# A hybrid transformer block: FFN, attention with mLSTM mixer, FFN

A Trainium2 kernel in Tile, and a series of changes to it. Each change is traced through the code, then its result is given.

The kernel runs 512 tokens of width 1024 through a gated FFN, a mixer that joins grouped attention with an mLSTM branch, and a second FFN. In the products with weights each fp32 operand is split into a high and a low F32R part, and three matmuls per product accumulate in one of eight PSUM banks of tag `pp`. Weights arrive by DMA on the sync queue, are split by ScalarE and VectorE in `load_w`, and rotate through tagged slots. The attention loop projects the next head while it finishes the previous one: `exchange` and `turn` for head `h - 1` stand between the `qk_proj` calls of head `h`, and `values` stands after the last of them. Tile derives every semaphore from the reads and writes of the tiles, and a tag's slot passes on once all accesses of its earlier tile are done.

## The inputs

The reference program's inputs, by name, type and shape:

~~~text
x: float32 [1, 512, 1024]
ffn1_pre_g: float32 [1, 1024]
ffn1_w_gate: float32 [1, 1024, 2816]
ffn1_w_up: float32 [1, 1024, 2816]
ffn1_w_down: float32 [1, 2816, 1024]
ffn1_post_g: float32 [1, 1024]
mix_pre_g: float32 [1, 1024]
w_in: float32 [1, 1024, 10760]
conv_w: float32 [1, 4, 2048]
conv_b: float32 [1, 2048]
mlstm_i_bias: float32 [1, 4]
mlstm_f_bias: float32 [1, 4]
mlstm_head_g: float32 [1, 1024]
w_att_branch: float32 [1, 512, 1024]
w_mlstm_branch: float32 [1, 1024, 1024]
w_out: float32 [1, 1024, 1024]
mix_post_g: float32 [1, 1024]
ffn2_pre_g: float32 [1, 1024]
ffn2_w_gate: float32 [1, 1024, 2816]
ffn2_w_up: float32 [1, 1024, 2816]
ffn2_w_down: float32 [1, 2816, 1024]
ffn2_post_g: float32 [1, 1024]
~~~

## The kernel

This version passes the check below.

~~~python
from contextlib import ExitStack, nullcontext
import numpy as np
import concourse.bass as bass
import concourse.tile as tile
from concourse import mybir
from concourse.masks import make_identity
from concourse._compat import with_exitstack
F32 = mybir.dt.float32
F32R = mybir.dt.float32r
BF16 = mybir.dt.bfloat16
AF = mybir.ActivationFunctionType
ALU = mybir.AluOpType
P = 128
T = 512
NT = T // P
D = 1024
KD = D // P
FF = 2816
NF = FF // P
EPS = 1e-6
NEG = -1.0e30
HEADS = 4
DH = 128
MH = 4
MDH = 256
KEEP = 4
WMAX = 1024
EARLY = 2
WARM = 28
FLUSH = ((0, 2), (1, 0))
@with_exitstack
def tile_hybrid_block(ctx: ExitStack, tc: tile.TileContext, a: dict):
    nc = tc.nc
    const = ctx.enter_context(tc.tile_pool(name="const", bufs=1))
    wpool = ctx.enter_context(tc.tile_pool(name="wpool", bufs=1))
    act = ctx.enter_context(tc.tile_pool(name="act", bufs=1))
    small = ctx.enter_context(tc.tile_pool(name="small", bufs=4))
    psum = ctx.enter_context(tc.tile_pool(name="psum", bufs=8, space=bass.MemoryType.PSUM))
    def bank(name):
        return psum.tile([P, 512], F32, tag="pp", name=name)
    def pair(name):
        return [bank(f"{name}_{b}") for b in range(2)]
    warm = act.tile([P, 512], BF16, tag="tmp", bufs=1, name="warm")[:, 0:256]
    nc.vector.memset(warm, 0.0)
    wbank = bank("warm")
    for i in range(WARM):
        nc.tensor.matmul(wbank[:, 0:256], lhsT=warm[:, 0:P], rhs=warm, start=True, stop=True)
    ident = const.tile([P, P], F32, name="ident")
    make_identity(nc, ident)
    nhalf = const.tile([P, 4], F32, name="nhalf")
    nc.vector.memset(nhalf, -0.5)
    def load_w(src, name, n=1024, after=()):
        wf = wpool.tile([P, WMAX], F32, tag="wf", bufs=3, name=f"wf_{name}")[:, :n]
        nc.sync.dma_start(wf, src)
        with ExitStack() as st:
            for i in after:
                st.enter_context(tc.issue_after(i))
            wh = wpool.tile([P, WMAX], F32R, tag="wh", bufs=5, name=f"wh_{name}")[:, :n]
            nc.scalar.copy(wh, wf)
            wl = wpool.tile([P, WMAX], F32R, tag="wl", bufs=5, name=f"wl_{name}")[:, :n]
            nc.vector.tensor_tensor(wl, wf, wh.bitcast(F32), op=ALU.subtract)
        return wh, wl
    def gain(src, name, eng=None):
        g = act.tile([P, D], F32, tag="gain", bufs=2, name=f"g_{name}")
        (eng or nc.gpsimd).dma_start(g, src.partition_broadcast(P))
        return g
    def rsqrt(v, n, name):
        r = small.tile([P, n], F32, tag="r", name=f"r_{name}")
        nc.gpsimd.tensor_tensor(r, v, nhalf[:, :n], op=ALU.pow)
        return r
    BANKS = (slice(0, 512), slice(512, 1024))
    def square(src, ss, b, name, half=False):
        junk = act.tile([P, 512], BF16, tag="junk", bufs=1, name=f"jk_{name}{b}")
        nc.scalar.activation(junk, src, AF.Square, scale=(2 if half else 1) * D ** -0.5, accum_out=ss[:, b:b + 1])
    def mean_rsqrt(ss, name, half=False):
        v = small.tile([P, 1], F32, tag="v", name=f"v_{name}")
        nc.vector.scalar_tensor_tensor(v, ss[:, 0:1], (4 if half else 1) * EPS, ss[:, 1:2], op0=ALU.add, op1=ALU.add)
        return rsqrt(v, 1, name)
    xs = [const.tile([P, D], F32, name=f"x{t}") for t in range(NT)]
    def scratch(name, *where):
        pool, tag = where
        return pool.tile([P, D], F32, tag=tag, bufs=1, name=name)
    def prenorm(t, g, where, name):
        h = scratch(f"h_{name}{t}", *where)
        ss = small.tile([P, 2], F32, tag="ss", name=f"ss_{name}{t}")
        for b, c in enumerate(BANKS):
            square(xs[t][:, c], ss, b, f"{name}{t}")
        r = mean_rsqrt(ss, f"{name}{t}")
        for c in BANKS:
            nc.vector.tensor_tensor(h[:, c], xs[t][:, c], g[:, c], op=ALU.mult)
        nc.vector.tensor_scalar(h[:, BANKS[0]], h[:, BANKS[0]], r, None, op0=ALU.mult)
        nc.scalar.mul(h[:, BANKS[1]], h[:, BANKS[1]], r)
        return h
    def prenorm_first(t, g, where, after=None):
        h = scratch(f"h_f1{t}", *where)
        ss = small.tile([P, 2], F32, tag="ss", name=f"s1_{t}")[:, 0:1]
        with tc.issue_after(after) if after else nullcontext():
            nc.scalar.activation(h, xs[t], AF.Square, scale=D ** -0.5, accum_out=ss)
        nc.vector.tensor_scalar(ss, ss, EPS, None, op0=ALU.add)
        r = rsqrt(ss, 1, f"f1{t}")
        for c in BANKS:
            nc.vector.scalar_tensor_tensor(h[:, c], xs[t][:, c], r, g[:, c], op0=ALU.mult, op1=ALU.mult)
        return h
    def turn_norm(t, h, hTh, hTl, name):
        pt = pair(f"pt_{name}{t}")
        dst = slice(t * P, (t + 1) * P)
        for b in range(2):
            for k in range(4):
                nc.tensor.transpose(pt[b][:, k * P:(k + 1) * P], h[:, (4 * b + k) * P:(4 * b + k + 1) * P], ident)
            ks = slice(4 * b, 4 * b + 4)
            src = pt[b].rearrange("p (k c) -> p k c", c=P)
            last = nc.scalar.copy(hTh[:, ks, dst], src)
            low = nc.vector.tensor_tensor(hTl[:, ks, dst], src, hTh[:, ks, dst].bitcast(F32), op=ALU.subtract)
        return last.ins, low.ins
    class PostNorm:
        def __init__(self, t, g, where, name, half=False):
            self.t, self.g, self.name, self.half = t, g, f"p{name}{t}", half
            self.fg = scratch(f"fg_{name}{t}", *where)
            self.ss = small.tile([P, 2], F32, tag="sp", name=f"sp_{name}{t}")
        def bank(self, acc, b):
            square(acc[b], self.ss, b, self.name, self.half)
            if b:
                r = mean_rsqrt(self.ss, self.name, self.half)
            nc.vector.tensor_tensor(self.fg[:, BANKS[b]], acc[b], self.g[:, BANKS[b]], op=ALU.mult)
            if not b:
                return
            x = xs[self.t]
            for c in BANKS:
                nc.vector.scalar_tensor_tensor(x[:, c], self.fg[:, c], r, x[:, c], op0=ALU.mult, op1=ALU.add)
    def ws(out, w, nk, xh, xl, tok=slice(0, T)):
        wh, wl = w
        terms = [(wh, x, k) for k in range(nk) for x in (xh, xl)] + [(wl, xh, k) for k in range(nk)]
        for n, (wt, x, k) in enumerate(terms):
            nc.tensor.matmul(out, lhsT=wt[:, k * P:(k + 1) * P], rhs=x[:, k, tok], start=n == 0,
                             stop=n == len(terms) - 1)
    def by_halves(groups, hTh, hTl, todo):
        for hf in range(2):
            tok = slice(hf * T // 2, (hf + 1) * T // 2)
            for n, (outs, ws_) in enumerate(groups):
                for i, (w, x) in enumerate(((0, hTh), (0, hTl), (1, hTh))):
                    for b in range(2):
                        for k in range(KD):
                            nc.tensor.matmul(outs[b][:, tok], lhsT=ws_[b][w][:, k * P:(k + 1) * P], rhs=x[:, k, tok],
                                             start=i + k + hf == 0, stop=hf == 1 and i == 2 and k == KD - 1,
                                             skip_group_check=True)
                    if hf == 0 and (n, i) in FLUSH:
                        flush(todo)
    def new_hT(name):
        hTh = act.tile([P, KD, T], F32R, tag="hTh", name=f"hTh_{name}")
        hTl = act.tile([P, KD, T], F32R, tag="hTl", name=f"hTl_{name}")
        return hTh, hTl
    def down(pool, n, chunk_src, get_x, post, finish, todo, name):
        pins = []
        accs = [None] * NT
        held = []
        for kk in range(n):
            xh, xl = get_x(kk)
            wh, wl = load_w(chunk_src(kk), f"{name}d{kk}")
            if kk < n - KEEP:
                for t in range(NT):
                    if kk == 0:
                        accs[t] = pair(f"acc_{name}{t}")
                    for b in range(2):
                        step(accs[t][b], xh, xl, wh, wl, t, b, kk == 0, False)
            else:
                held.append((xh, xl, wh, wl))
        for t in range(NT):
            pn = post(t)
            for b in range(2):
                for i, (xh, xl, wh, wl) in enumerate(held):
                    step(accs[t][b], xh, xl, wh, wl, t, b, False, i == len(held) - 1)
                if b and t >= 2:
                    pins.extend(flush(todo) or ())
                pn.bank(accs[t], b)
            finish(t)
        return pins[2:]
    def step(out, xh, xl, wh, wl, t, b, first, last):
        tk = slice(t * P, (t + 1) * P)
        cs = slice(b * 512, (b + 1) * 512)
        nc.tensor.matmul(out, lhsT=xh[:, tk], rhs=wh[:, cs], start=first, stop=False)
        nc.tensor.matmul(out, lhsT=xl[:, tk], rhs=wh[:, cs], start=False, stop=False)
        nc.tensor.matmul(out, lhsT=xh[:, tk], rhs=wl[:, cs], start=False, stop=last)
    def flush(todo):
        return todo.pop(0)() if todo else None
    def ffn(pool, todo, first_w, hT, wgu, wd, post, finish, name, later=None, pins=()):
        hTh, hTl = hT
        aT = pool.tile([P, NF, T], F32, name=f"aT_{name}")
        def close(f, pg):
            s = pool.tile([P, T], F32, tag="s", bufs=2, name=f"s_{name}{f}")
            nc.scalar.activation(s, pg[0], AF.Silu)
            nc.vector.tensor_tensor(aT[:, f, :], pg[1], s, op=ALU.mult)
        early = []
        for f in range(EARLY):
            wg, wu = first_w if first_w and f == 0 else [load_w(wgu[f, b], f"{name}gu{f}{b}", after=pins if f + b else ()) for b in range(2)]
            early.append((wg, wu, pair(f"pg_{name}{f}")))
        by_halves([(pg, (wg, wu)) for wg, wu, pg in early], hTh, hTl, todo)
        for f in range(EARLY):
            close(f, early[f][2])
        if later:
            later()
        for f in range(EARLY, NF):
            wg = load_w(wgu[f, 0], f"{name}g{f}")
            wu = load_w(wgu[f, 1], f"{name}u{f}")
            pg = pair(f"pg_{name}{f}")
            ws(pg[0], wg, KD, hTh, hTl)
            ws(pg[1], wu, KD, hTh, hTl)
            close(f, pg)
        def get_x(kk):
            ah = pool.tile([P, T], F32R, tag="ah", bufs=5, name=f"ah_{name}{kk}")
            al = pool.tile([P, T], F32R, tag="al", bufs=5, name=f"al_{name}{kk}")
            nc.scalar.copy(ah, aT[:, kk, :])
            nc.vector.tensor_tensor(al, aT[:, kk, :], ah.bitcast(F32), op=ALU.subtract)
            return ah, al
        return down(pool, NF, lambda kk: wd[kk], get_x, post, finish, todo, name)
    with tc.tile_pool(name="ffn_a", bufs=1) as fa:
        hbuf = [(act, "h"), (fa, "h2")]
        tbuf = [(act, "tmp"), (fa, "tmp2")]
        def load_x(t):
            nc.sync.dma_start(xs[t], a["x"][t * P:(t + 1) * P, :])
        load_x(0)
        g_pre = gain(a["ffn1_pre_g"], "f1pre", eng=nc.sync)
        load_x(1)
        hT1 = new_hT("f1")
        for t in range(2):
            h = prenorm_first(t, g_pre, (hbuf + tbuf)[t])
            pins = turn_norm(t, h, *hT1, "f1")
            turned = pins[0]
        first_w = [load_w(a["wgu1"][0, b], f"agu0{b}", after=pins if b else ()) for b in range(2)]
        todo = []
        for t in range(2, NT):
            load_x(t)
        for t in range(2, NT):
            h = prenorm_first(t, g_pre, (hbuf + tbuf)[t], turned)
            todo.append(lambda t=t, h=h: turn_norm(t, h, *hT1, "f1"))
        gains = []
        def load_gains():
            gains.append(gain(a["ffn1_post_g"], "f1post"))
            gains.append(gain(a["mix_pre_g"], "mpre"))
        hT = []
        def post1(t):
            if t == 2:
                hT.extend(new_hT("mx"))
            return PostNorm(t, gains[0], tbuf[t % 2], "f1", True)
        def finish1(t):
            h = prenorm(t, gains[1], hbuf[t % 2], "mx")
            todo.append(lambda: turn_norm(t, h, *hT, "mx"))
        pins = ffn(fa, todo, first_w, hT1, a["wgu1"], a["wd1"], post1, finish1, "a", load_gains)
    hTh, hTl = hT
    mctx = ExitStack()
    mix = mctx.enter_context(tc.tile_pool(name="mix", bufs=1))
    atth = mix.tile([P, HEADS, T], F32R, name="atth")
    attl = mix.tile([P, HEADS, T], F32R, name="attl")
    cw = mix.tile([P, 16, 5], F32, name="cw")
    nc.gpsimd.dma_start(cw, a["convwb"])
    actx = ExitStack()
    ap_ = actx.enter_context(tc.tile_pool(name="attn", bufs=1))
    ropeC = ap_.tile([32, 1, T], F32, name="ropeC")
    ropeS = ap_.tile([32, 1, T], F32, name="ropeS")
    nc.gpsimd.dma_start(ropeC, a["ropeC"])
    nc.gpsimd.dma_start(ropeS, a["ropeS"])
    masks = ap_.tile([P, 512], BF16, name="masks")
    nc.gpsimd.dma_start(masks, a["masks"])
    perm = ap_.tile([P, 72], F32, name="perm")
    nc.gpsimd.dma_start(perm, a["perm"])
    by4, by32, mod4, div32 = perm[:, 0:32], perm[:, 32:64], perm[:, 64:68], perm[:, 68:72]
    gb = mix.tile([4, 2], F32, name="gb")
    nc.gpsimd.dma_start(gb, a["gbias"])
    SWAP = [(i + 16) % 32 for i in range(32)]
    def qk_evac(h, g, pq):
        q = ap_.tile([P, 2, T], F32, tag="qk", bufs=4, name=f"qk_{h}{g}")
        for b in range(2):
            nc.scalar.copy(q[:, b, :], pq[b])
        for b in range(2):
            sw = act.tile([32, T], F32, tag="h", bufs=1, name=f"sw_{h}{g}{b}")
            nc.vector.stream_shuffle(sw, q[0:32, b, :], SWAP)
            nc.vector.tensor_tensor(q[0:32, b, :], q[0:32, b, :], ropeC[:, 0, :], op=ALU.mult)
            nc.vector.tensor_tensor(sw, sw, ropeS[:, 0, :], op=ALU.mult)
            nc.vector.tensor_tensor(q[0:32, b, :], q[0:32, b, :], sw, op=ALU.add)
        return q
    qk_of = {}
    def qk_proj(h, g):
        w = [load_w(a["wqk"][h, g, b], f"qk{h}{g}{b}") for b in range(2)]
        pq = pair(f"pq{h}{g}")
        for b in range(2):
            ws(pq[b], w[b], KD, hTh, hTl)
        qk_of[h, g] = qk_evac(h, g, pq)
    def xs_step(out, k, tk, wh, wl, cs, first, last):
        nc.tensor.matmul(out, lhsT=hTh[:, k, tk], rhs=wh[:, cs], start=first, stop=False, skip_group_check=True)
        nc.tensor.matmul(out, lhsT=hTl[:, k, tk], rhs=wh[:, cs], start=False, stop=False, skip_group_check=True)
        nc.tensor.matmul(out, lhsT=hTh[:, k, tk], rhs=wl[:, cs], start=False, stop=last, skip_group_check=True)
    v0 = ap_.tile([P, NT, 512], F32, name="v0")
    def v0_proj():
        pv = [bank(f"pv0{j}") for j in range(NT)]
        for c in range(4):
            wh, wl = load_w(a["wv0"][c], f"v0{c}")
            for j in range(NT):
                for k2 in range(2):
                    k = 2 * c + k2
                    xs_step(pv[j], k, slice(j * P, (j + 1) * P), wh, wl,
                            slice(k2 * 512, (k2 + 1) * 512), k == 0, k == KD - 1)
        for j in range(NT):
            nc.scalar.copy(v0[:, j, :], pv[j])
    gts = mix.tile([P, NT, 8], F32, name="gts")
    def v12_proj(h):
        n = 264 if h == 0 else 256
        pv = [bank(f"pw{h}{i}") for i in range(4 if h == 0 else 2)]
        per = 3 if h == 0 else 4
        for k0 in range(0, KD, per):
            ks = min(per, KD - k0)
            src = a["wv12a"][:, k0 * n:(k0 + ks) * n] if h == 0 else a["wv12"][h - 1, k0 // 4]
            wh, wl = load_w(src, f"w{h}{k0}", ks * n)
            for j in range(NT):
                out = pv[j][:, 0:n] if h == 0 else pv[j // 2][:, (j % 2) * n:(j % 2 + 1) * n]
                for i in range(ks):
                    k = k0 + i
                    xs_step(out, k, slice(j, T, 4), wh, wl, slice(i * n, (i + 1) * n),
                            k == 0 and (h == 0 or j % 2 == 0), k == KD - 1)
        v = ap_.tile([P, NT, 256], F32, tag="v12", bufs=2, name=f"v12_{h}")
        if h == 0:
            for j in range(NT):
                nc.scalar.copy(v[:, j, :], pv[j][:, 0:256])
                nc.vector.tensor_copy(gts[:, j, :], pv[j][:, 256:264])
        else:
            for i in range(2):
                nc.scalar.copy(v[:, 2 * i:2 * i + 2, :].rearrange("p a b -> p (a b)"), pv[i])
        return v
    SC = DH ** -0.5
    def scores(h):
        q = [qk_of[h, g] for g in range(3)]
        ps0, ps1 = pair(f"ps0{h}"), pair(f"ps1{h}")
        for tb in range(NT):
            lo = 0 if tb else P
            nc.tensor.matmul(ps0[tb // 2][:, tb % 2 * 256 + lo:(tb % 2 + 1) * 256], lhsT=q[0][:, 0, tb * P:(tb + 1) * P],
                             rhs=q[0][:, 1, max(tb - 1, 0) * P:(tb + 1) * P], start=True, stop=True)
        for j in range(NT):
            for g in (1, 2):
                o = j % 2 * 256 + (g - 1) * P
                nc.tensor.matmul(ps1[j // 2][:, o:o + P], lhsT=q[g][:, 0, j::4], rhs=q[g][:, 1, j::4], start=True, stop=True)
        sm = ap_.tile([P, 8, 256], F32, tag="sm", bufs=1, name=f"sm{h}")
        val = small.tile([P, 2, 8], F32, tag="val", name=f"val{h}")
        nm = small.tile([P, 8], F32, tag="nm", name=f"nm{h}")
        for half, ps in enumerate((ps0, ps1)):
            for i in range(NT):
                lo = P if half == 0 and i == 0 else 0
                nc.vector.tensor_tensor_reduce(out=sm[:, 4 * half + i, lo:], in0=ps[i // 2][:, i % 2 * 256 + lo:(i % 2 + 1) * 256],
                                               in1=masks[:, half * 256 + lo:(half + 1) * 256], scale=1.0, scalar=NEG,
                                               op0=ALU.add, op1=ALU.max,
                                               accum_out=val[:, 0, 4 * half + i:4 * half + i + 1])
            hs = slice(4 * half, 4 * half + 4)
            nc.vector.tensor_scalar(nm[:, hs], val[:, 0, hs], -SC, None, op0=ALU.mult)
        for i in range(8):
            lo = P if i == 0 else 0
            nc.scalar.activation(sm[:, i, lo:], sm[:, i, lo:], AF.Exp, scale=SC, bias=nm[:, i:i + 1],
                                 accum_out=val[:, 1, i:i + 1])
        return sm, val
    def exchange(h, sm, val):
        ln = ap_.tile([P, 8, 32], F32, tag="ln", bufs=1, name=f"ln{h}")
        lc = ap_.tile([P, 2, 32, 4], F32, tag="lc", bufs=1, name=f"lc{h}")
        for v in range(2):
            nc.vector.tensor_tensor(ln[:, 4 * v:4 * v + 4, :], val[:, v, 0:4, None].broadcast_to([P, 4, 32]),
                                    by4[:, None, :].broadcast_to([P, 4, 32]), op=ALU.mult)
            nc.vector.tensor_tensor(lc[:, v, :, :], by32[:, :, None].broadcast_to([P, 32, 4]),
                                    val[:, v, None, 4:8].broadcast_to([P, 32, 4]), op=ALU.mult)
        pe = bank(f"pe{h}")
        for v in range(2):
            nc.tensor.matmul(pe[:, 8 * v:8 * v + 4], lhsT=lc[:, v].rearrange("p a b -> p (a b)"), rhs=div32,
                             start=True, stop=True)
            nc.tensor.matmul(pe[:, 8 * v + 4:8 * v + 8],
                             lhsT=ln[:, 4 * v:4 * v + 4].rearrange("p a b -> p (a b)"), rhs=mod4,
                             start=True, stop=True)
        om, ol = pe[:, 0:8], pe[:, 8:16]
        mm_ = small.tile([P, 8], F32, tag="mm", name=f"mm{h}")
        nc.vector.tensor_tensor(mm_, val[:, 0, :], om, op=ALU.max)
        ee = small.tile([P, 2, 8], F32, tag="ee", name=f"ee{h}")
        nc.vector.tensor_tensor(ee[:, 0, :], val[:, 0, :], mm_, op=ALU.subtract)
        nc.vector.tensor_tensor(ee[:, 1, :], om, mm_, op=ALU.subtract)
        nc.scalar.activation(ee, ee, AF.Exp, scale=SC)
        l = small.tile([P, 2, 8], F32, tag="l", name=f"l{h}")
        nc.vector.tensor_tensor(l[:, 0, :], ee[:, 0, :], val[:, 1, :], op=ALU.mult)
        nc.vector.tensor_tensor(l[:, 1, :], ee[:, 1, :], ol, op=ALU.mult)
        w = small.tile([P, 8], F32, tag="w", name=f"w{h}")
        nc.vector.tensor_tensor(w, l[:, 0, :], l[:, 1, :], op=ALU.add)
        nc.vector.reciprocal(w, w)
        nc.vector.tensor_tensor(w, w, ee[:, 0, :], op=ALU.mult)
        for i in range(8):
            lo = P if i == 0 else 0
            nc.vector.tensor_scalar(sm[:, i, lo:], sm[:, i, lo:], w[:, i:i + 1], None, op0=ALU.mult)
    def turn(h, sm):
        pT = ap_.tile([P, 16, P], F32, tag="pT", bufs=1, name=f"pT{h}")
        for half in range(2):
            for b in range(2):
                pt = bank(f"pt{h}{half}{b}")
                lo = P if half == 0 and b == 0 else 0
                for i in range(lo // P, 4):
                    nc.tensor.transpose(pt[:, i * P:(i + 1) * P],
                                        sm[:, 4 * half + 2 * b + i // 2, (i % 2) * P:(i % 2 + 1) * P], ident)
                o = 8 * half + 4 * b
                nc.scalar.copy(pT[:, o:o + 4, :].rearrange("p a b -> p (a b)")[:, lo:], pt[:, lo:])
        return pT
    def values(h, pT, v12):
        o = bank(f"o{h}")
        hc = slice(h * P, (h + 1) * P)
        for tb in range(NT):
            for b in ((0, 1) if tb else (1,)):
                nc.tensor.matmul(o[:, tb * P:(tb + 1) * P], lhsT=v0[:, tb - 1 + b, hc], rhs=pT[:, 2 * tb + b, :],
                                 start=tb == 0, stop=False, skip_group_check=True)
        for j in range(NT):
            for g in range(2):
                nc.tensor.matmul(o[:, j::4], lhsT=v12[:, j, g * P:(g + 1) * P], rhs=pT[:, 8 + 2 * j + g, :],
                                 start=False, stop=j == 3 and g == 1, skip_group_check=True)
        nc.scalar.copy(atth[:, h, :], o)
        nc.vector.tensor_tensor(attl[:, h, :], o, atth[:, h, :].bitcast(F32), op=ALU.subtract)
    def m_qk_proj(h, pi, between=None):
        pq = pair(f"pm{h}{pi}")
        w = [load_w(a["wmqk"][h, 2 * pi + b], f"mqk{h}{pi}{b}") for b in range(2)]
        ws(pq[0], w[0], KD, hTh, hTl)
        if between is not None:
            between()
        ws(pq[1], w[1], KD, hTh, hTl)
        return pq
    def m_qk_conv(h, pi, pq, qk):
        zz = act.tile([P, 2, T], F32, tag="h", bufs=1, name=f"z{h}{pi}")
        th = act.tile([P, 2, T], F32, tag="tmp", bufs=1, name=f"th{h}{pi}")
        for b in range(2):
            ct = (0 if pi == 0 else 8) + 2 * h + b
            z, src = zz[:, b, :], pq[b]
            nc.scalar.activation(z, src, AF.Identity, scale=cw[:, ct, 3:4], bias=cw[:, ct, 4:5])
            for s in (1, 2, 3):
                nc.vector.scalar_tensor_tensor(z[:, s:], src[:, :T - s], cw[:, ct, 3 - s:4 - s], z[:, s:],
                                               op0=ALU.mult, op1=ALU.add)
        nc.scalar.activation(th, zz, AF.Tanh, scale=0.5)
        nc.vector.scalar_tensor_tensor(zz, th, 1.0, zz, op0=ALU.add, op1=ALU.mult)
        hi, lo = (x[:, 2 * pi:2 * pi + 2, :] for x in qk)
        nc.scalar.copy(hi, zz)
        nc.vector.tensor_tensor(lo, zz, hi.bitcast(F32), op=ALU.subtract)
    pq0 = [pair(f"pq0{g}") for g in range(2)]
    w0 = [[load_w(a["wqk"][0, g, b], f"qk0{g}{b}", after=pins if g + b else ()) for b in range(2)] for g in range(2)]
    by_halves([(pq0[g], w0[g]) for g in range(2)], hTh, hTl, todo)
    for g in range(2):
        qk_of[0, g] = qk_evac(0, g, pq0[g])
    qk_proj(0, 2)
    v0_proj()
    v12 = v12_proj(0)
    sm, val = scores(0)
    ga = act.tile([4, 2, T], F32, tag="tmp", bufs=1, name="ga")
    gb4 = act.tile([4, 2, T], F32, tag="h", bufs=1, name="gb4")
    gc4 = act.tile([4, 2, T], F32, tag="gain", bufs=2, name="gc4")
    gi, lf = ga[:, 0, :], ga[:, 1, :]
    Fc, cc = gb4[:, 0, :], gb4[:, 1, :]
    ones4, Gm = gc4[:, 0, :], gc4[:, 1, :]
    selr = act.tile([4, D], F32R, tag="gain", bufs=2, name="selr")
    Gh = selr[:, 512:1024]
    Gl = mix.tile([4, T], F32R, name="Gl")
    cT = mix.tile([P, 32], F32, name="cT")
    def gates():
        pg = pair("pgate")
        for j in range(NT):
            for b in range(2):
                nc.tensor.transpose(pg[b][0:4, j::4], gts[:, j, 4 * b:4 * b + 4], ident)
        nc.scalar.activation(gi, pg[0][0:4, :], AF.Identity, bias=gb[:, 0:1])
        nc.scalar.activation(Gm, pg[1][0:4, :], AF.Identity, bias=gb[:, 1:2])
        nc.vector.scalar_tensor_tensor(lf, Gm, -1.0, Gm, op0=ALU.mult, op1=ALU.max)
        nc.scalar.activation(lf, lf, AF.Exp, scale=-1.0)
        nc.scalar.activation(lf, lf, AF.Ln, bias=1.0)
        nc.vector.scalar_tensor_tensor(lf, Gm, 0.0, lf, op0=ALU.min, op1=ALU.subtract)
        nc.vector.memset(ones4, 1.0)
        nc.vector.tensor_tensor_scan(Fc, ones4, lf, 0.0, op0=ALU.mult, op1=ALU.add)
        nc.vector.tensor_tensor(cc, gi, Fc, op=ALU.subtract)
        nc.vector.tensor_tensor_scan(Gm, cc, cc, 0.0, op0=ALU.max, op1=ALU.max)
        nc.vector.tensor_copy(Gh, Gm)
        nc.vector.tensor_tensor(Gl, Gm, Gh.bitcast(F32), op=ALU.subtract)
        nc.vector.tensor_tensor(Fc, Fc, Gm, op=ALU.add)
        nc.scalar.activation(Fc, Fc, AF.Exp, scale=-1.0)
    def gates_turn():
        ptg = bank("ptg")
        for sb in range(NT):
            nc.tensor.transpose(ptg[:, sb * 4:sb * 4 + 4], cc[:, sb * P:(sb + 1) * P], ident[0:4, 0:4])
            nc.tensor.transpose(ptg[:, 16 + sb * 4:20 + sb * 4], Fc[:, sb * P:(sb + 1) * P], ident[0:4, 0:4])
        nc.vector.tensor_copy(cT, ptg[:, 0:32])
    gates()
    nc.gpsimd.dma_start(selr[:, 0:512], a["sel"])
    caus = mix.tile([P, 1, P], F32, name="caus")
    nc.gpsimd.dma_start(caus[:, 0, :], a["caus"])
    hg = act.tile([P, 1, D], F32, tag="gain", bufs=2, name="hg")
    nc.gpsimd.dma_start(hg[:, 0, :], a["mlstm_head_g"].partition_broadcast(P))
    for h in range(1, HEADS):
        qk_proj(h, 0)
        exchange(h - 1, sm, val)
        if h == 1:
            gates_turn()
        qk_proj(h, 1)
        pT = turn(h - 1, sm)
        qk_proj(h, 2)
        values(h - 1, pT, v12)
        v12 = v12_proj(h)
        sm, val = scores(h)
    pqs = [m_qk_proj(0, 0)]
    exchange(3, sm, val)
    tail = []
    pqs.append(m_qk_proj(0, 1, lambda: tail.append(turn(3, sm))))
    values(3, tail[0], v12)
    actx.close()
    mm = mctx.enter_context(tc.tile_pool(name="mm", bufs=1))
    MLTAGS = [("m0h", "m0l"), ("m1h", "m1l"), ("m2h", "m2l"), ("Eh", "El")]
    mlT = []
    lctx = ExitStack()
    lp = lctx.enter_context(tc.tile_pool(name="mlstm", bufs=1))
    def new_mqk(h):
        return [lp.tile([P, 4, T], F32R, tag=f"mqk{x}", bufs=1, name=f"mqk{x}{h}") for x in "hl"]
    qk = new_mqk(0)
    for pi in range(2):
        m_qk_conv(0, pi, pqs[pi], qk)
    def m_vo(h):
        pv = [bank(f"pvo{h}{j}") for j in range(NT)]
        for c in range(4):
            wh, wl = load_w(a["wvo"][h, c], f"vo{h}{c}")
            for j in range(NT):
                out = pv[j]
                tk = slice(j * P, (j + 1) * P)
                for k2 in range(2):
                    k = 2 * c + k2
                    cs = slice(k2 * 512, (k2 + 1) * 512)
                    nc.tensor.matmul(out, lhsT=hTh[:, k, tk], rhs=wh[:, cs], start=k == 0, stop=False)
                    nc.tensor.matmul(out, lhsT=hTl[:, k, tk], rhs=wh[:, cs], start=False, stop=False)
                    nc.tensor.matmul(out, lhsT=hTh[:, k, tk], rhs=wl[:, cs], start=False, stop=k == KD - 1)
        vm = [lp.tile([P, NT, MDH + 2], F32R, tag=f"vm{x}", bufs=1, name=f"vm{x}{h}") for x in "hl"]
        so = lp.tile([P, NT, MDH], F32, tag="so", bufs=1, name=f"so{h}")
        nc.scalar.activation(vm[0][:, :, MDH:], ident[:, 0:2 * NT].rearrange("p (a b) -> p a b", b=2), AF.Identity,
                             scale=0.0, bias=1.0)
        nc.scalar.mul(vm[1][:, :, MDH:], ident[:, 0:2 * NT].rearrange("p (a b) -> p a b", b=2), 0.0)
        for j in range(NT):
            nc.scalar.copy(vm[0][:, j, 0:MDH], pv[j][:, 0:MDH])
            nc.vector.tensor_tensor(vm[1][:, j, 0:MDH], pv[j][:, 0:MDH], vm[0][:, j, 0:MDH].bitcast(F32),
                                    op=ALU.subtract)
            nc.scalar.activation(so[:, j, :], pv[j][:, MDH:512], AF.Tanh, scale=0.5)
            nc.vector.scalar_tensor_tensor(so[:, j, :], so[:, j, :], 1.0, hg[:, 0, h * MDH:(h + 1) * MDH],
                                           op0=ALU.add, op1=ALU.mult)
        return vm, so
    OFF = (0, 512, 1024, 896)
    def m_decay(h):
        gbc = bank(f"pb{h}")
        nc.tensor.matmul(gbc, lhsT=selr[:, h * P:(h + 1) * P], rhs=Gh, start=True, stop=False)
        nc.tensor.matmul(gbc, lhsT=selr[:, h * P:(h + 1) * P], rhs=Gl, start=False, stop=True)
        gd = lp.tile([P, NT, P], F32, tag="gd", bufs=1, name=f"gd{h}")
        nc.vector.tensor_tensor(gd, gbc.rearrange("p (a b) -> p a b", b=P), caus.broadcast_to([P, NT, P]), op=ALU.add)
        E = lp.tile([P, 1280], F32, tag="E", bufs=1, name=f"E{h}")
        for sb in range(NT):
            bias = cT[:, sb * 4 + h:sb * 4 + h + 1]
            nc.scalar.activation(E[:, OFF[sb]:OFF[sb] + P], gd[:, sb, :], AF.Exp, scale=-1.0, bias=bias)
            n = T - (sb + 1) * P
            if n:
                nc.scalar.activation(E[:, OFF[sb] + P:OFF[sb] + P + n], gbc[:, (sb + 1) * P:], AF.Exp,
                                     scale=-1.0, bias=bias)
        return E
    def m_scores(h, qk, E):
        pa = [bank(f"pa{h}{i}") for i in range(3)]
        for sb in range(NT):
            n = T - sb * P
            out = pa[OFF[sb] // 512][:, OFF[sb] % 512:OFF[sb] % 512 + n]
            terms = [(x, y, dk) for x, y in ((0, 0), (0, 1), (1, 0)) for dk in range(2)]
            for i, (x, y, dk) in enumerate(terms):
                nc.tensor.matmul(out, lhsT=qk[x][:, 2 + dk, sb * P:(sb + 1) * P], rhs=qk[y][:, dk, sb * P:],
                                 start=i == 0, stop=i == 5)
        Eh = mm.tile([P, 1280], F32R, tag="Eh", bufs=1, name=f"Eh{h}")
        El = mm.tile([P, 1280], F32R, tag="El", bufs=1, name=f"El{h}")
        for i in range(3):
            c = slice(512 * i, 512 * i + (256 if i == 2 else 512))
            nc.vector.scalar_tensor_tensor(E[:, c], pa[i][:, 0:c.stop - c.start], 1.0 / 64.0, E[:, c],
                                           op0=ALU.mult, op1=ALU.mult)
            nc.scalar.copy(Eh[:, c], E[:, c])
            nc.vector.tensor_tensor(El[:, c], E[:, c], Eh[:, c].bitcast(F32), op=ALU.subtract)
        return Eh, El
    def m_out(h, E, vm, so):
        ml = so
        for i in range(2):
            po = pair(f"po{h}{i}")
            dn = small.tile([P, 2], F32, tag="dn", name=f"dn{h}{i}")
            ss = small.tile([P, 2], F32, tag="ssm", name=f"ssm{h}{i}")
            for b in range(2):
                tb = 2 * i + b
                terms = [(x, y, sb) for sb in range(tb + 1) for x, y in ((0, 0), (1, 0), (0, 1))]
                for n, (x, y, sb) in enumerate(terms):
                    o = OFF[sb] + (tb - sb) * P
                    nc.tensor.matmul(po[b][:, 0:MDH + 2], lhsT=E[x][:, o:o + P], rhs=vm[y][:, sb, :],
                                     start=n == 0, stop=n == len(terms) - 1)
                e1 = cT[:, 16 + 4 * tb + h:16 + 4 * tb + h + 1]
                d = dn[:, b:b + 1]
                nc.vector.tensor_tensor(d, po[b][:, MDH:MDH + 1], e1, op=ALU.max)
                nc.vector.scalar_tensor_tensor(d, po[b][:, MDH:MDH + 1], -1.0, d, op0=ALU.mult, op1=ALU.max)
            nc.vector.reciprocal(dn, dn)
            for b in range(2):
                junk = lp.tile([P, MDH], F32, tag="gd", bufs=1, name=f"jm{h}{i}{b}")
                nc.scalar.activation(junk, po[b][:, 0:MDH], AF.Square, scale=dn[:, b:b + 1],
                                     accum_out=ss[:, b:b + 1])
            v = small.tile([P, 2], F32, tag="vm", name=f"vv{h}{i}")
            nc.vector.tensor_scalar(v, ss, 1.0 / MDH, EPS, op0=ALU.mult, op1=ALU.add)
            r = rsqrt(v, 2, f"m{h}{i}")
            rr = small.tile([P, 2], F32, tag="rr", name=f"rr{h}{i}")
            nc.vector.tensor_tensor(rr, r, dn, op=ALU.mult)
            for b in range(2):
                tb = 2 * i + b
                nc.vector.scalar_tensor_tensor(ml[:, tb, :], po[b][:, 0:MDH], rr[:, b:b + 1], so[:, tb, :],
                                               op0=ALU.mult, op1=ALU.mult)
    def m_turn(h, ml):
        pt = pair(f"pml{h}")
        hi, lo = (mm.tile([P, 2, T], F32R, tag=g, bufs=1, name=f"ml{g}{h}") for g in MLTAGS[h])
        mlT.append((hi, lo))
        for tb in range(NT):
            for d in range(2):
                nc.tensor.transpose(pt[d][:, tb * P:(tb + 1) * P], ml[:, tb, d * P:(d + 1) * P], ident)
        for d in range(2):
            nc.scalar.mul(hi[:, d, :], pt[d], 0.5)
            nc.vector.scalar_tensor_tensor(lo[:, d, :], pt[d], 0.5, hi[:, d, :].bitcast(F32),
                                           op0=ALU.mult, op1=ALU.subtract)
    t1s = {}
    def branch_gates(dt):
        wg = [load_w(a["wgm"][dt, b], f"gm{dt}{b}") for b in range(2)]
        p1 = pair(f"p1_{dt}")
        for b in range(2):
            ws(p1[b], wg[b], KD, hTh, hTl)
        t1 = act.tile([P, 2, T], F32, tag=("h", "tmp")[dt % 2], bufs=1, name=f"t1_{dt}")
        for b in range(2):
            nc.scalar.activation(t1[:, b, :], p1[b], AF.Tanh, scale=0.5)
        t1s[dt] = t1
    E = m_decay(0)
    for h in range(MH):
        vm, so = m_vo(h)
        EE = m_scores(h, qk, E)
        if h + 1 < MH:
            qk = new_mqk(h + 1)
            m_qk_conv(h + 1, 0, m_qk_proj(h + 1, 0), qk)
        else:
            branch_gates(0)
        m_out(h, EE, vm, so)
        if h + 1 < MH:
            m_qk_conv(h + 1, 1, m_qk_proj(h + 1, 1), qk)
            E = m_decay(h + 1)
        else:
            branch_gates(1)
        m_turn(h, so)
    lctx.close()
    gctx = ExitStack()
    mg = gctx.enter_context(tc.tile_pool(name="merge", bufs=1))
    meTh = mg.tile([P, KD, T], F32R, name="meTh")
    meTl = mg.tile([P, KD, T], F32R, name="meTl")
    class Tiles:
        def __init__(self, i):
            self.i = i
        def __getitem__(self, key):
            _, k, tok = key
            return mlT[k // 2][self.i][:, k % 2, tok]
    mlTh, mlTl = Tiles(0), Tiles(1)
    wA = None
    for dt in range(KD):
        if dt % 2 == 0:
            wA = load_w(a["wA"][dt // 2], f"wA{dt}")
        wM = load_w(a["wM"][dt], f"wM{dt}")
        p2 = pair(f"p2_{dt}")
        o = (dt % 2) * 512
        ws(p2[0], (wA[0][:, o:o + 512], wA[1][:, o:o + 512]), HEADS, atth, attl)
        ws(p2[1], wM, KD, mlTh, mlTl)
        t1 = t1s[dt]
        for b in range(2):
            nc.vector.scalar_tensor_tensor(t1[:, b, :], t1[:, b, :], 1.0, p2[b], op0=ALU.add, op1=ALU.mult)
        nc.vector.tensor_tensor(t1[:, 0, :], t1[:, 0, :], t1[:, 1, :], op=ALU.add)
        nc.scalar.mul(meTh[:, dt, :], t1[:, 0, :], 0.5)
        nc.vector.scalar_tensor_tensor(meTl[:, dt, :], t1[:, 0, :], 0.5, meTh[:, dt, :].bitcast(F32),
                                       op0=ALU.mult, op1=ALU.subtract)
        if dt + 2 < KD:
            branch_gates(dt + 2)
    g_mpost = gain(a["mix_post_g"], "mpost")
    g_f2pre = gain(a["ffn2_pre_g"], "f2pre")
    hT2 = []
    def post2(t):
        if t == 2:
            hT2.extend(new_hT("f2"))
        return PostNorm(t, g_mpost, [(act, "tmp"), (mm, "m0h")][t % 2], "mx")
    def finish2(t):
        h = prenorm(t, g_f2pre, [(act, "h"), (mm, "m0l")][t % 2], "f2")
        todo.append(lambda: turn_norm(t, h, *hT2, "f2"))
    pins = down(mg, KD, lambda kk: a["wout"][kk], lambda kk: (meTh[:, kk, :], meTl[:, kk, :]), post2, finish2, todo, "o")
    gctx.close()
    mctx.close()
    g_post2 = gain(a["ffn2_post_g"], "f2post")
    with tc.tile_pool(name="ffn_b", bufs=1) as fb:
        def post3(t):
            return PostNorm(t, g_post2, [(act, "tmp"), (fb, "tmp2")][t % 2], "f2", True)
        def finish3(t):
            for c in BANKS:
                nc.sync.dma_start(a["out"][t * P:(t + 1) * P, c], xs[t][:, c])
        ffn(fb, todo, None, hT2, a["wgu2"], a["wd2"], post3, finish3, "b", pins=pins)
def _consts():
    half = 16
    inv = np.power(np.float32(500000.0), -(np.arange(half, dtype=np.float32) * np.float32(2.0) / np.float32(32.0)))
    ang = np.arange(T, dtype=np.float32)[None, :] * inv.astype(np.float32)[:, None]
    c, s = np.cos(ang).astype(np.float32), np.sin(ang).astype(np.float32)
    import ml_dtypes
    p = np.arange(P)[:, None]
    i = np.arange(P)[None, :]
    masks = np.zeros((P, 512), np.float32)
    masks[:, 0:128] = np.where(p - (i - P) <= 128, 0.0, NEG)
    masks[:, 128:256] = np.where(p - i >= 0, 0.0, NEG)
    masks[:, 256:384] = masks[:, 128:256]
    masks[:, 384:512] = np.where((p - i >= 0) & ((p - i) % 4 == 0), 0.0, NEG)
    perm = np.zeros((P, 72), np.float32)
    c32, c4 = np.arange(32)[None, :], np.arange(4)[None, :]
    perm[:, 0:32] = p // 4 == c32
    perm[:, 32:64] = p % 32 == c32
    perm[:, 64:68] = p % 4 == c4
    perm[:, 68:72] = p // 32 == c4
    sel = np.zeros((4, MH * P), np.float32)
    for h in range(MH):
        sel[h, h * P:(h + 1) * P] = 1.0
    caus = np.where(np.arange(P)[None, :] >= p, 0.0, -NEG).astype(np.float32)
    return {
        "ropeC": np.concatenate([c, c])[:, None, :], "ropeS": np.concatenate([-s, s])[:, None, :],
        "masks": masks.astype(ml_dtypes.bfloat16), "sel": sel, "caus": caus, "perm": perm,
    }
def _layout(inp):
    f = lambda n: np.asarray(inp[n])[0]
    def cols(w):
        k, n = w.shape
        return w.reshape(k // P, P, n // P, P).transpose(2, 1, 0, 3).reshape(n // P, P, k)
    def rows(w):
        k, n = w.shape
        return w.reshape(k // (2 * P), 2, P, n).transpose(0, 2, 1, 3).reshape(k // (2 * P), P, 2 * n)
    r = {"x": np.asarray(inp["x"])[0]}
    for i, n in ((1, "ffn1"), (2, "ffn2")):
        r[f"wgu{i}"] = np.stack([cols(f(f"{n}_w_gate")), cols(f(f"{n}_w_up"))], 1)
        r[f"wd{i}"] = f(f"{n}_w_down").reshape(NF, P, D)
        r[f"{n}_pre_g"], r[f"{n}_post_g"] = f(f"{n}_pre_g"), f(f"{n}_post_g")
    r["mix_pre_g"], r["mix_post_g"], r["mlstm_head_g"] = f("mix_pre_g"), f("mix_post_g"), f("mlstm_head_g")
    w = f("w_in")
    qa, ka, va = w[:, 0:1536], w[:, 1536:3072], w[:, 3072:4608]
    qkm, vm, om = w[:, 4608:6656], w[:, 6656:7680], w[:, 7680:8704]
    wi, wf_, ga, gm = w[:, 8704:8708], w[:, 8708:8712], w[:, 8712:9736], w[:, 9736:10760]
    q, k = cols(qa).reshape(3, 4, P, D), cols(ka).reshape(3, 4, P, D)
    r["wqk"] = np.stack([q, k], 2).transpose(1, 0, 2, 3, 4)
    r["wv0"] = rows(va[:, 0:512])
    def rows4(w):
        n = w.shape[1]
        return w.reshape(2, 4, P, n).transpose(0, 2, 1, 3).reshape(2, P, 4 * n)
    v12 = [np.concatenate([va[:, 512 + h * P:512 + (h + 1) * P], va[:, 1024 + h * P:1024 + (h + 1) * P]], 1)
           for h in range(4)]
    r["wv12a"] = np.concatenate([v12[0], wi, wf_], 1).reshape(KD, P, 264).transpose(1, 0, 2).reshape(P, KD * 264)
    r["wv12"] = np.stack([rows4(v) for v in v12[1:]])
    r["gbias"] = np.stack([f("mlstm_i_bias"), f("mlstm_f_bias")], 1)
    qm, km = cols(qkm[:, 0:1024]), cols(qkm[:, 1024:2048])
    r["wmqk"] = np.stack([np.concatenate([qm[2 * h:2 * h + 2], km[2 * h:2 * h + 2]]) for h in range(4)])
    r["wvo"] = np.stack([rows(np.concatenate([vm[:, h * 256:(h + 1) * 256], om[:, h * 256:(h + 1) * 256]], 1))
                         for h in range(4)])
    r["wgm"] = np.stack([cols(ga), cols(gm)], 1)
    r["wA"] = cols(f("w_att_branch")).reshape(4, 2, P, 512).transpose(0, 2, 1, 3).reshape(4, P, 1024)
    r["wM"] = cols(f("w_mlstm_branch"))
    r["wout"] = f("w_out").reshape(KD, P, D)
    cw = np.concatenate([f("conv_w"), f("conv_b")[None, :]], 0)
    r["convwb"] = cw.reshape(5, 16, P).transpose(2, 1, 0)
    return r
def kernel(**inputs):
    import concourse.bacc as bacc
    from concourse.bass_utils import run_bass_kernel_spmd
    nc = bacc.Bacc("TRN2", target_bir_lowering=False, num_devices=1)
    arrays, aps = {}, {}
    for name, v in {**_layout(inputs), **_consts()}.items():
        v = np.ascontiguousarray(v)
        arrays[f"in_{name}"] = v
        aps[name] = nc.dram_tensor(f"in_{name}", v.shape, mybir.dt.from_np(v.dtype), kind="ExternalInput").ap()
    aps["out"] = nc.dram_tensor("out_0", (T, D), F32, kind="ExternalOutput").ap()
    with tile.TileContext(nc) as tc:
        tile_hybrid_block(tc, aps)
    r = run_bass_kernel_spmd(nc, [arrays], core_ids=[0])
    return r.results[0]["out_0"].reshape(1, T, D)
~~~

## The check

Each version is built for the chip and then run in the instruction-level simulator with its race detector on. The run must end, and the outputs must be finite and agree with the reference within bounds. A version can fail by a data race (a PSUM bank conflict among them), a semaphore race, a deadlock, NaN or inf, wrong values, a read of memory that it has not written, or a refusal by the build. The simulator fills memory that was never written with NaN and refuses most reads of bytes that still belong to an earlier tile. Tile gives a tile its slot at its first write; tiles of one tag take their slots in the order in which the code first writes them, while other ready work may be reordered; a deadlock over slots is found when the kernel is built.

## Change 1, to the kernel above

~~~diff
--- before.py
+++ after.py
@@ -289,40 +289,32 @@
         nc.tensor.matmul(out, lhsT=hTl[:, k, tk], rhs=wh[:, cs], start=False, stop=False, skip_group_check=True)
         nc.tensor.matmul(out, lhsT=hTh[:, k, tk], rhs=wl[:, cs], start=False, stop=last, skip_group_check=True)
     v0 = ap_.tile([P, NT, 512], F32, name="v0")
-    def v0_proj():
-        pv = [bank(f"pv0{j}") for j in range(NT)]
+    gts = mix.tile([P, NT, 8], F32, name="gts")
+    def v0_proj(half):
+        n = 260
+        pv = [bank(f"pv0{half}{j}") for j in range(NT)]
+        for k0 in range(0, KD, 3):
+            ks = min(3, KD - k0)
+            wh, wl = load_w(a["wv0"][half, :, k0 * n:(k0 + ks) * n], f"v0{half}{k0}", ks * n)
+            for j in range(NT):
+                for i in range(ks):
+                    k = k0 + i
+                    xs_step(pv[j][:, 0:n], k, slice(j * P, (j + 1) * P), wh, wl, slice(i * n, (i + 1) * n),
+                            k == 0, k == KD - 1)
+        for j in range(NT):
+            nc.scalar.copy(v0[:, j, half * 256:(half + 1) * 256], pv[j][:, 0:256])
+            nc.vector.tensor_copy(gts[:, j, 4 * half:4 * half + 4], pv[j][:, 256:260])
+    def v12_proj(hp):
+        pv = [bank(f"pw{hp}{j}") for j in range(NT)]
         for c in range(4):
-            wh, wl = load_w(a["wv0"][c], f"v0{c}")
+            wh, wl = load_w(a["wv12"][hp, c], f"w{hp}{c}")
             for j in range(NT):
                 for k2 in range(2):
                     k = 2 * c + k2
-                    xs_step(pv[j], k, slice(j * P, (j + 1) * P), wh, wl,
-                            slice(k2 * 512, (k2 + 1) * 512), k == 0, k == KD - 1)
+                    xs_step(pv[j], k, slice(j, T, 4), wh, wl, slice(k2 * 512, (k2 + 1) * 512), k == 0, k == KD - 1)
+        v = ap_.tile([P, NT, 512], F32, tag="v12", bufs=2, name=f"v12_{hp}")
         for j in range(NT):
-            nc.scalar.copy(v0[:, j, :], pv[j])
-    gts = mix.tile([P, NT, 8], F32, name="gts")
-    def v12_proj(h):
-        n = 264 if h == 0 else 256
-        pv = [bank(f"pw{h}{i}") for i in range(4 if h == 0 else 2)]
-        per = 3 if h == 0 else 4
-        for k0 in range(0, KD, per):
-            ks = min(per, KD - k0)
-            src = a["wv12a"][:, k0 * n:(k0 + ks) * n] if h == 0 else a["wv12"][h - 1, k0 // 4]
-            wh, wl = load_w(src, f"w{h}{k0}", ks * n)
-            for j in range(NT):
-                out = pv[j][:, 0:n] if h == 0 else pv[j // 2][:, (j % 2) * n:(j % 2 + 1) * n]
-                for i in range(ks):
-                    k = k0 + i
-                    xs_step(out, k, slice(j, T, 4), wh, wl, slice(i * n, (i + 1) * n),
-                            k == 0 and (h == 0 or j % 2 == 0), k == KD - 1)
-        v = ap_.tile([P, NT, 256], F32, tag="v12", bufs=2, name=f"v12_{h}")
-        if h == 0:
-            for j in range(NT):
-                nc.scalar.copy(v[:, j, :], pv[j][:, 0:256])
-                nc.vector.tensor_copy(gts[:, j, :], pv[j][:, 256:264])
-        else:
-            for i in range(2):
-                nc.scalar.copy(v[:, 2 * i:2 * i + 2, :].rearrange("p a b -> p (a b)"), pv[i])
+            nc.scalar.copy(v[:, j, :], pv[j])
         return v
     SC = DH ** -0.5
     def scores(h):
@@ -439,7 +431,8 @@
     for g in range(2):
         qk_of[0, g] = qk_evac(0, g, pq0[g])
     qk_proj(0, 2)
-    v0_proj()
+    for half in range(2):
+        v0_proj(half)
     v12 = v12_proj(0)
     sm, val = scores(0)
     ga = act.tile([4, 2, T], F32, tag="tmp", bufs=1, name="ga")
@@ -456,7 +449,7 @@
         pg = pair("pgate")
         for j in range(NT):
             for b in range(2):
-                nc.tensor.transpose(pg[b][0:4, j::4], gts[:, j, 4 * b:4 * b + 4], ident)
+                nc.tensor.transpose(pg[b][0:4, j * P:(j + 1) * P], gts[:, j, 4 * b:4 * b + 4], ident)
         nc.scalar.activation(gi, pg[0][0:4, :], AF.Identity, bias=gb[:, 0:1])
         nc.scalar.activation(Gm, pg[1][0:4, :], AF.Identity, bias=gb[:, 1:2])
         nc.vector.scalar_tensor_tensor(lf, Gm, -1.0, Gm, op0=ALU.mult, op1=ALU.max)
@@ -492,7 +485,8 @@
         pT = turn(h - 1, sm)
         qk_proj(h, 2)
         values(h - 1, pT, v12)
-        v12 = v12_proj(h)
+        if h == 2:
+            v12 = v12_proj(1)
         sm, val = scores(h)
     pqs = [m_qk_proj(0, 0)]
     exchange(3, sm, val)
@@ -736,14 +730,11 @@
     wi, wf_, ga, gm = w[:, 8704:8708], w[:, 8708:8712], w[:, 8712:9736], w[:, 9736:10760]
     q, k = cols(qa).reshape(3, 4, P, D), cols(ka).reshape(3, 4, P, D)
     r["wqk"] = np.stack([q, k], 2).transpose(1, 0, 2, 3, 4)
-    r["wv0"] = rows(va[:, 0:512])
-    def rows4(w):
-        n = w.shape[1]
-        return w.reshape(2, 4, P, n).transpose(0, 2, 1, 3).reshape(2, P, 4 * n)
+    v0g = [np.concatenate([va[:, h * 256:(h + 1) * 256], g], 1) for h, g in enumerate((wi, wf_))]
+    r["wv0"] = np.stack([v.reshape(KD, P, 260).transpose(1, 0, 2).reshape(P, KD * 260) for v in v0g])
     v12 = [np.concatenate([va[:, 512 + h * P:512 + (h + 1) * P], va[:, 1024 + h * P:1024 + (h + 1) * P]], 1)
            for h in range(4)]
-    r["wv12a"] = np.concatenate([v12[0], wi, wf_], 1).reshape(KD, P, 264).transpose(1, 0, 2).reshape(P, KD * 264)
-    r["wv12"] = np.stack([rows4(v) for v in v12[1:]])
+    r["wv12"] = np.stack([rows(np.concatenate(v12[2 * hp:2 * hp + 2], 1)) for hp in range(2)])
     r["gbias"] = np.stack([f("mlstm_i_bias"), f("mlstm_f_bias")], 1)
     qm, km = cols(qkm[:, 0:1024]), cols(qkm[:, 1024:2048])
     r["wmqk"] = np.stack([np.concatenate([qm[2 * h:2 * h + 2], km[2 * h:2 * h + 2]]) for h in range(4)])
~~~

The change projects `v0` in two halves that carry the gate columns into `gts`, projects `v12` for two heads at a time, makes the `pg` writes in `gates` contiguous, and repacks `wv0` and `wv12`. Two things are to be checked: whether the columns of `v12` that `values` slices belong to head `h`, and whether the token order of `gts` matches the columns of `pg` it is transposed into.

`_layout` packs `np.concatenate(v12[2 * hp:2 * hp + 2], 1)`, so a `v12` tile has 512 columns per `j`: head `2 * hp` in 0:256 and head `2 * hp + 1` in 256:512. The calls do receive the tile of their pair: `values(0)` and `values(1)` run before `v12 = v12_proj(1)` in pass 2, while `values(2)` and `values(3)` run after it. Inside `values`, however, the operand is `v12[:, j, g * P:(g + 1) * P]` with `g` 0 or 1, which spans columns 0:256 for every `h`. Head 1 therefore uses head 0's values and head 3 uses head 2's, and columns 256:512 are never read.

For the gates, `v0_proj` takes tokens `slice(j * P, (j + 1) * P)`, so row p of `gts[:, j, ...]` is token 128j + p, and the transpose puts it in column 128j + p of `pg[b]`. Half 0 carries `wi` and half 1 `wf`, as `gb` expects. That place holds; `atth` and `attl` for heads 1 and 3 carry wrong values.

Verdict: it gives wrong values.

Result: the version gave wrong values.

~~~text
output 0 (1, 512, 1024): relative error 1.479e-01 (under 2e-2 is asked for); farthest at (0, 4, 439): -4.272648811340332 for 0.5364313125610352
~~~

## Change 2, to the kernel above

~~~diff
--- before.py
+++ after.py
@@ -456,7 +456,7 @@
         pg = pair("pgate")
         for j in range(NT):
             for b in range(2):
-                nc.tensor.transpose(pg[b][0:4, j::4], gts[:, j, 4 * b:4 * b + 4], ident)
+                nc.tensor.transpose(pg[b][0:4, j * P:(j + 1) * P], gts[:, j, 4 * b:4 * b + 4], ident)
         nc.scalar.activation(gi, pg[0][0:4, :], AF.Identity, bias=gb[:, 0:1])
         nc.scalar.activation(Gm, pg[1][0:4, :], AF.Identity, bias=gb[:, 1:2])
         nc.vector.scalar_tensor_tensor(lf, Gm, -1.0, Gm, op0=ALU.mult, op1=ALU.max)
~~~

The change makes each transpose in `gates` write a contiguous block of 128 columns of `pg[b]` in place of every fourth column, and leaves the code that fills `gts` as it was. Two things are to be checked: whether the columns of `pg` stand in the token order that the scans over `lf` and `cc` need, and whether every column the activations read has been written.

`gts` is still filled by `v12_proj(0)`, whose `xs_step` takes tokens `slice(j, T, 4)`. Row p of `gts[:, j, :]` is thus token 4p + j. The new transpose sends that row to column 128j + p of `pg[b]`. Column 1 then holds token 4, column 127 token 508 and column 128 token 1.

`nc.vector.tensor_tensor_scan(Fc, ones4, lf, 0.0, op0=ALU.mult, op1=ALU.add)` sums along columns, so at column 128, which stands for token 128, it has added tokens 0, 4, ..., 508 and then token 1. The maximum scan over `cc` runs in the same order. `m_decay` and `m_out` index `Gh`, `Gl` and `cT` by true token position against `qk` and `vm`, which are in token order, so the mLSTM decays and denominators come from the wrong tokens.

Coverage is complete: four blocks of 128 fill all 512 columns of rows 0:4 in both banks, so both activations read written data. The gates are finite but permuted, and every head of the mLSTM branch is wrong.

Verdict: it gives wrong values.

Result: the version gave wrong values.

~~~text
output 0 (1, 512, 1024): relative error 7.908e-01 (under 2e-2 is asked for); farthest at (0, 314, 514): 5.638289928436279 for -5.458057403564453
~~~

## Change 3, to the kernel above

~~~diff
--- before.py
+++ after.py
@@ -289,40 +289,32 @@
         nc.tensor.matmul(out, lhsT=hTl[:, k, tk], rhs=wh[:, cs], start=False, stop=False, skip_group_check=True)
         nc.tensor.matmul(out, lhsT=hTh[:, k, tk], rhs=wl[:, cs], start=False, stop=last, skip_group_check=True)
     v0 = ap_.tile([P, NT, 512], F32, name="v0")
-    def v0_proj():
-        pv = [bank(f"pv0{j}") for j in range(NT)]
+    gts = mix.tile([P, NT, 8], F32, name="gts")
+    def v0_proj(half):
+        n = 260
+        pv = [bank(f"pv0{half}{j}") for j in range(NT)]
+        for k0 in range(0, KD, 3):
+            ks = min(3, KD - k0)
+            wh, wl = load_w(a["wv0"][half, :, k0 * n:(k0 + ks) * n], f"v0{half}{k0}", ks * n)
+            for j in range(NT):
+                for i in range(ks):
+                    k = k0 + i
+                    xs_step(pv[j][:, 0:n], k, slice(j * P, (j + 1) * P), wh, wl, slice(i * n, (i + 1) * n),
+                            k == 0, k == KD - 1)
+        for j in range(NT):
+            nc.scalar.copy(v0[:, j, half * 256:(half + 1) * 256], pv[j][:, 0:256])
+            nc.vector.tensor_copy(gts[:, j, 4 * half:4 * half + 4], pv[j][:, 256:260])
+    def v12_proj(hp):
+        pv = [bank(f"pw{hp}{j}") for j in range(NT)]
         for c in range(4):
-            wh, wl = load_w(a["wv0"][c], f"v0{c}")
+            wh, wl = load_w(a["wv12"][hp, c], f"w{hp}{c}")
             for j in range(NT):
                 for k2 in range(2):
                     k = 2 * c + k2
-                    xs_step(pv[j], k, slice(j * P, (j + 1) * P), wh, wl,
-                            slice(k2 * 512, (k2 + 1) * 512), k == 0, k == KD - 1)
+                    xs_step(pv[j], k, slice(j, T, 4), wh, wl, slice(k2 * 512, (k2 + 1) * 512), k == 0, k == KD - 1)
+        v = ap_.tile([P, NT, 512], F32, tag="v12", bufs=2, name=f"v12_{hp}")
         for j in range(NT):
-            nc.scalar.copy(v0[:, j, :], pv[j])
-    gts = mix.tile([P, NT, 8], F32, name="gts")
-    def v12_proj(h):
-        n = 264 if h == 0 else 256
-        pv = [bank(f"pw{h}{i}") for i in range(4 if h == 0 else 2)]
-        per = 3 if h == 0 else 4
-        for k0 in range(0, KD, per):
-            ks = min(per, KD - k0)
-            src = a["wv12a"][:, k0 * n:(k0 + ks) * n] if h == 0 else a["wv12"][h - 1, k0 // 4]
-            wh, wl = load_w(src, f"w{h}{k0}", ks * n)
-            for j in range(NT):
-                out = pv[j][:, 0:n] if h == 0 else pv[j // 2][:, (j % 2) * n:(j % 2 + 1) * n]
-                for i in range(ks):
-                    k = k0 + i
-                    xs_step(out, k, slice(j, T, 4), wh, wl, slice(i * n, (i + 1) * n),
-                            k == 0 and (h == 0 or j % 2 == 0), k == KD - 1)
-        v = ap_.tile([P, NT, 256], F32, tag="v12", bufs=2, name=f"v12_{h}")
-        if h == 0:
-            for j in range(NT):
-                nc.scalar.copy(v[:, j, :], pv[j][:, 0:256])
-                nc.vector.tensor_copy(gts[:, j, :], pv[j][:, 256:264])
-        else:
-            for i in range(2):
-                nc.scalar.copy(v[:, 2 * i:2 * i + 2, :].rearrange("p a b -> p (a b)"), pv[i])
+            nc.scalar.copy(v[:, j, :], pv[j])
         return v
     SC = DH ** -0.5
     def scores(h):
@@ -332,8 +324,8 @@
             lo = 0 if tb else P
             nc.tensor.matmul(ps0[tb // 2][:, tb % 2 * 256 + lo:(tb % 2 + 1) * 256], lhsT=q[0][:, 0, tb * P:(tb + 1) * P],
                              rhs=q[0][:, 1, max(tb - 1, 0) * P:(tb + 1) * P], start=True, stop=True)
-        for j in range(NT):
-            for g in (1, 2):
+        for g in (1, 2):
+            for j in range(NT):
                 o = j % 2 * 256 + (g - 1) * P
                 nc.tensor.matmul(ps1[j // 2][:, o:o + P], lhsT=q[g][:, 0, j::4], rhs=q[g][:, 1, j::4], start=True, stop=True)
         sm = ap_.tile([P, 8, 256], F32, tag="sm", bufs=1, name=f"sm{h}")
@@ -406,7 +398,7 @@
                                  start=tb == 0, stop=False, skip_group_check=True)
         for j in range(NT):
             for g in range(2):
-                nc.tensor.matmul(o[:, j::4], lhsT=v12[:, j, g * P:(g + 1) * P], rhs=pT[:, 8 + 2 * j + g, :],
+                nc.tensor.matmul(o[:, j::4], lhsT=v12[:, j, (2 * (h % 2) + g) * P:(2 * (h % 2) + g + 1) * P], rhs=pT[:, 8 + 2 * j + g, :],
                                  start=False, stop=j == 3 and g == 1, skip_group_check=True)
         nc.scalar.copy(atth[:, h, :], o)
         nc.vector.tensor_tensor(attl[:, h, :], o, atth[:, h, :].bitcast(F32), op=ALU.subtract)
@@ -439,7 +431,8 @@
     for g in range(2):
         qk_of[0, g] = qk_evac(0, g, pq0[g])
     qk_proj(0, 2)
-    v0_proj()
+    for half in range(2):
+        v0_proj(half)
     v12 = v12_proj(0)
     sm, val = scores(0)
     ga = act.tile([4, 2, T], F32, tag="tmp", bufs=1, name="ga")
@@ -456,7 +449,7 @@
         pg = pair("pgate")
         for j in range(NT):
             for b in range(2):
-                nc.tensor.transpose(pg[b][0:4, j::4], gts[:, j, 4 * b:4 * b + 4], ident)
+                nc.tensor.transpose(pg[b][0:4, j * P:(j + 1) * P], gts[:, j, 4 * b:4 * b + 4], ident)
         nc.scalar.activation(gi, pg[0][0:4, :], AF.Identity, bias=gb[:, 0:1])
         nc.scalar.activation(Gm, pg[1][0:4, :], AF.Identity, bias=gb[:, 1:2])
         nc.vector.scalar_tensor_tensor(lf, Gm, -1.0, Gm, op0=ALU.mult, op1=ALU.max)
@@ -492,7 +485,8 @@
         pT = turn(h - 1, sm)
         qk_proj(h, 2)
         values(h - 1, pT, v12)
-        v12 = v12_proj(h)
+        if h == 2:
+            v12 = v12_proj(1)
         sm, val = scores(h)
     pqs = [m_qk_proj(0, 0)]
     exchange(3, sm, val)
@@ -736,14 +730,11 @@
     wi, wf_, ga, gm = w[:, 8704:8708], w[:, 8708:8712], w[:, 8712:9736], w[:, 9736:10760]
     q, k = cols(qa).reshape(3, 4, P, D), cols(ka).reshape(3, 4, P, D)
     r["wqk"] = np.stack([q, k], 2).transpose(1, 0, 2, 3, 4)
-    r["wv0"] = rows(va[:, 0:512])
-    def rows4(w):
-        n = w.shape[1]
-        return w.reshape(2, 4, P, n).transpose(0, 2, 1, 3).reshape(2, P, 4 * n)
+    v0g = [np.concatenate([va[:, h * 256:(h + 1) * 256], g], 1) for h, g in enumerate((wi, wf_))]
+    r["wv0"] = np.stack([v.reshape(KD, P, 260).transpose(1, 0, 2).reshape(P, KD * 260) for v in v0g])
     v12 = [np.concatenate([va[:, 512 + h * P:512 + (h + 1) * P], va[:, 1024 + h * P:1024 + (h + 1) * P]], 1)
            for h in range(4)]
-    r["wv12a"] = np.concatenate([v12[0], wi, wf_], 1).reshape(KD, P, 264).transpose(1, 0, 2).reshape(P, KD * 264)
-    r["wv12"] = np.stack([rows4(v) for v in v12[1:]])
+    r["wv12"] = np.stack([rows(np.concatenate(v12[2 * hp:2 * hp + 2], 1)) for hp in range(2)])
     r["gbias"] = np.stack([f("mlstm_i_bias"), f("mlstm_f_bias")], 1)
     qm, km = cols(qkm[:, 0:1024]), cols(qkm[:, 1024:2048])
     r["wmqk"] = np.stack([np.concatenate([qm[2 * h:2 * h + 2], km[2 * h:2 * h + 2]]) for h in range(4)])
~~~

The change projects `v0` in halves with the gate columns, projects `v12` per pair of heads with a matching slice in `values`, makes the `pg` writes in `gates` contiguous, and puts `g` outermost in the `ps1` loop of `scores`. Two things are to be checked: whether each `values` call multiplies by its own head's columns of `v12`, and whether `gts` rows match the token order of `pg`.

Each `v12` tile holds 512 columns per `j`, with head `2 * hp` in 0:256 and head `2 * hp + 1` in 256:512. `values` starts its slice at `(2 * (h % 2) + g) * P`: columns 0 and 128 for even `h`, 256 and 384 for odd. `values(0)` and `values(1)` run before pass 2 rebinds the name by `v12_proj(1)`; `values(2)` and `values(3)` run after. Each head meets its own columns, and rows keep the `slice(j, T, 4)` order that `pT` has.

`v0_proj` takes tokens `slice(j * P, (j + 1) * P)`, so row p of `gts[:, j, ...]` is token 128j + p, which the transpose puts in column 128j + p. Half 0 brings `wi` into columns 0:4 and half 1 `wf` into 4:8, matching `pg[0]` and `pg[1]`; both halves precede `gates()`.

In `scores`, the eight `ps1` products are single matmuls with `start=True, stop=True` into disjoint 128-column blocks, so putting `g` outermost interrupts no open sum. Tag `v12` makes two tiles for its two slots, and the four banks of each projection are copied out in the same call, so no slot is waited for in a circle.

Verdict: it passes the check.

Result: the version passed the check.

## Change 4, on top of change 3

~~~diff
--- before.py
+++ after.py
@@ -324,8 +324,8 @@
             lo = 0 if tb else P
             nc.tensor.matmul(ps0[tb // 2][:, tb % 2 * 256 + lo:(tb % 2 + 1) * 256], lhsT=q[0][:, 0, tb * P:(tb + 1) * P],
                              rhs=q[0][:, 1, max(tb - 1, 0) * P:(tb + 1) * P], start=True, stop=True)
-        for g in (1, 2):
-            for j in range(NT):
+        for j in range(NT):
+            for g in (1, 2):
                 o = j % 2 * 256 + (g - 1) * P
                 nc.tensor.matmul(ps1[j // 2][:, o:o + P], lhsT=q[g][:, 0, j::4], rhs=q[g][:, 1, j::4], start=True, stop=True)
         sm = ap_.tile([P, 8, 256], F32, tag="sm", bufs=1, name=f"sm{h}")
~~~

The change swaps the two loops that fill `ps1` in `scores`, so that `j` is the outer loop and `g` the inner one, with the matmuls themselves unchanged. Two things are to be checked: whether a `start=True` matmul leaves intact the finished columns of the `ps1` bank it shares, and whether every tile of tag `qk` is fully read before a later `qk_evac` takes its slot.

A `ps1` bank serves two values of `j`, and `o = j % 2 * 256 + (g - 1) * P` gives columns 0, 128, 256 and 384, each 128 wide. Every product is one matmul with `start=True, stop=True`, so no sum is open when the next begins. By the Trainium skill, "PSUM — Partial Sum Buffer", the opening flag clears written-bits over the bank and leaves the data; only a later accumulating matmul would notice, and none follows in these banks before `tensor_tensor_reduce` reads them. All 512 columns survive.

Tag `qk` has four slots for twelve tiles, three per head. `scores(0)` stands before `qk_proj(1, 0)`, so the fourth tile takes the free slot and the fifth, head 1 with `g` 1, needs the slot of head 0's `g` 0 tile. That tile's last readers are the `ps0` matmuls of `scores(0)`, which use only tiles of head 0, all written already. The `g` 1 and `g` 2 tiles end their reads at `j` = 3 in the same call. No release depends on a later `qk_evac`, and each later head repeats these counts.

Verdict: it passes the check.

Result: the version passed the check.

## Change 5, to the kernel above

~~~diff
--- before.py
+++ after.py
@@ -332,8 +332,8 @@
             lo = 0 if tb else P
             nc.tensor.matmul(ps0[tb // 2][:, tb % 2 * 256 + lo:(tb % 2 + 1) * 256], lhsT=q[0][:, 0, tb * P:(tb + 1) * P],
                              rhs=q[0][:, 1, max(tb - 1, 0) * P:(tb + 1) * P], start=True, stop=True)
-        for j in range(NT):
-            for g in (1, 2):
+        for g in (1, 2):
+            for j in range(NT):
                 o = j % 2 * 256 + (g - 1) * P
                 nc.tensor.matmul(ps1[j // 2][:, o:o + P], lhsT=q[g][:, 0, j::4], rhs=q[g][:, 1, j::4], start=True, stop=True)
         sm = ap_.tile([P, 8, 256], F32, tag="sm", bufs=1, name=f"sm{h}")
~~~

The change swaps the two loops that fill `ps1` in `scores`, so that all four `j` blocks of `g` 1 are computed before those of `g` 2. Two things are to be checked: whether tiles of tag `qk` are released in an order that lets later `qk_evac` calls take their slots, and whether finished columns of a `ps1` bank survive later `start=True` matmuls into that bank.

Tag `qk` has `bufs=4`, and each head makes three tiles in the order `g` = 0, 1, 2. `scores(h)` reads the `g` 0 tile in the `ps0` loop, then the `g` 1 tile in four matmuls, then the `g` 2 tile in four, so last reads come in the order of first writes. All of them stand before `qk_proj(h + 1, 0)` in the code. Head 1's first tile takes the fourth slot; its second and third need those of head 0's `g` 0 and `g` 1, whose readers wait for tiles of head 0 and for `pp` banks that earlier code fills and empties. No `qk_evac` waits for a reader that itself waits for that `qk_evac`.

Bank `ps1[0]` now receives columns 0:128 and 256:384 from `g` 1, then 128:256 and 384:512 from `g` 2; `ps1[1]` likewise. Each is a complete product with `start=True, stop=True`. The Trainium skill, "PSUM — Partial Sum Buffer", says that such a start clears written-bits and not data, and it overwrites only its own 128 columns. The finished blocks stay for `tensor_tensor_reduce`, with the same operands and offsets.

Verdict: it passes the check.

Result: the version passed the check.
